# A change to a kernel

A Trainium2 kernel in raw Bass. Each change is traced through the code before it is run; then its result is given, and at the end why.

## The inputs

From the reference program:

~~~python
D_MODEL = 1024
BATCH = 1
SEQ = 512
DEPTH = 1
N_MIXERS = 2
POOL_EXPAND = 2
D_POOL = POOL_EXPAND * D_MODEL
POOL_WINDOWS = (2, 4, 8, 16)
N_POOL_GROUPS = len(POOL_WINDOWS)
POOL_GROUP = D_POOL // N_POOL_GROUPS
HEAD_DIM = 64
N_HEADS = D_MODEL // HEAD_DIM
N_KV = 4
HPG = N_HEADS // N_KV
D_ATT = N_HEADS * HEAD_DIM
D_KV = N_KV * HEAD_DIM
N_BRANCH = 3
CMP_BLOCK = 32
CMP_STRIDE = 16
CMP_HIDDEN = 4 * HEAD_DIM
SEL_BLOCK = 64
SEL_TOPN = 8
WINDOW = 256
Q_BLOCK = 64
NSA_SPLITS = (D_ATT, D_KV, D_KV, D_KV, D_KV, D_KV, D_KV, D_ATT, N_BRANCH * N_HEADS)
NSA_VALUE_SLOTS = (2, 4, 6)
D_NSA_IN = sum(NSA_SPLITS)
N_POOL_LAYERS = (DEPTH + N_MIXERS - 1) // N_MIXERS
N_NSA_LAYERS = DEPTH // N_MIXERS
DN_ALPHA = (2.0 * DEPTH) ** 0.25
DN_BETA = (8.0 * DEPTH) ** -0.25
LN_EPS = 1e-5
NEG_INF = -1e30
FORCE_SCORE = 1e9
CHUNK = 64
MIX_WIDTH = D_MODEL
CONV_W = MIX_WIDTH // 2
LRU_W = MIX_WIDTH - CONV_W
N_CONV_HEADS = 8
N_LRU_HEADS = 8
CONV_HD = CONV_W // N_CONV_HEADS
def setup_inputs(seed=0):
    out = dict(first_inputs(seed))
    for name, value in second_inputs(seed + 1).items():
        if name != "x":
            out[name + "_2"] = value
    return out
def setup_inputs(seed=0):
    import zlib
    import numpy as np
    out = dict(_drawn_inputs(seed))
    spreads = {}
    factors = {'pool_scale': 8.0,
     'norm1_g_2': 5.534,
     'conv_b_b_2': 3.409,
     'b_r_2': 21.672,
     'b_i_2': 8.0,
     'gn_a_2': 52.439,
     'gn_b_2': 59.463,
     'norm2_g_2': 25.721,
     'final_g_2': 25.55}
    for name, (base, spread) in spreads.items():
        noise = np.random.default_rng([zlib.crc32(name.encode()), seed]).standard_normal(out[name].shape)
        drawn = base * np.exp(spread * noise) if base else spread * noise
        out[name] = __import__('jax').numpy.asarray(drawn.astype(out[name].dtype))
    for name, factor in factors.items():
        out[name] = (out[name] * factor).astype(out[name].dtype)
    return out
~~~

## The kernel

This version passes the check below. Parts that the changes do not touch are left out, as marked.

~~~python
import concourse.bass as bass
from concourse import mybir
from contextlib import ExitStack
P = 128
T = 512
NT = T // P
DM = 1024
KD = DM // P
WINDOWS = (2, 4, 8, 16)
NG = len(WINDOWS)
GC = 4
PAD = 16
# ... lines 13 to 17 left out
NPAIR = 12
ADA_RING = 2
ADA_ACC = 3
WSLOTS = 4
NIN = NG * 8
NWO = 16
NRES = 6
NSEQ = NIN + NWO - NRES
FIRST2 = NIN + NWO
NJ = 4
XR, GR, GCT, XA, GB = range(5)
HEADS = 8
TOPK = 16
NKEYS = 128
DKH = 64
# ... lines 33 to 39 stand in the diff
LOWEST = -3.0e38
C_C, C_SCALE = 0, 8
C_CONVA, C_CONVB = 24, 36
C_CBB, C_BR, C_BI, C_LAM, C_GNA, C_GNB, NPAR = 52, 56, 60, 64, 68, 72, 76
def mixers_and_peer(nc, x, xT, par, ln_g, ln_b, w_in, w_grp, w_out, w_ada, b_ada, norm1, w_in2,
                    w_r, w_i, w_out2, norm2, w_q, keysT, experts, final_g, out):
    f32, u32, f32r = mybir.dt.float32, mybir.dt.uint32, mybir.dt.float32r
    ALU, ACT, AX = mybir.AluOpType, mybir.ActivationFunctionType, mybir.AxisListType
    with ExitStack() as ctx:
        def sb(name, shape, dt=f32):
            return ctx.enter_context(nc.sbuf_tensor(name, shape, dt))
        def sem(name):
            return ctx.enter_context(nc.semaphore(name))
        XRES = (nc.sbuf_base + 31) // 32 * 32
        xres = sb("xres", [P, NT, DM])
        ada = sb("ada", [P, 6, DM])
        LNW = (nc.sbuf_base + 31) // 32 * 32
        lnw = sb("lnw", [P, 2, DM])
        ident = sb("ident", [P, P])
# ... lines 59 to 63 left out
        stats = sb("stats", [P, 17])
        lnst = sb("lnst", [P, NT, 12])
# ... lines 66 to 77 left out
        w_hl = parts("w_hl", 32, WSLOTS - 1, DM)
        w_hl_lnw = nc.alloc_sbuf_tensor_at("w_hl_lnw", [P, 2, DM], f32r, offset=LNW)
        w_hl_top = nc.alloc_sbuf_tensor_at("w_hl_top", [P, 2, DM], f32r, offset=ARENA + 148 * 1024)
# ... lines 81 to 92 left out
        ntmp = view(118.375, DM)
# ... lines 94 to 97 left out
        wres_hl = parts("wres_hl", 76, 4, DM)
        wres2_hl = parts("wres2_hl", 60, NRES - 4, DM)
        h1tmp = view(108, 2 * DM).rearrange("p (a f) -> p a f", a=2)
        junk1 = view(118.375, DM)
        h1T_hl = parts("h1T_hl", 0, KD, T)
        wout2 = view(60, KD * DM).rearrange("p (k f) -> p k f", k=KD)
# ... lines 104 to 108 left out
        xtmp = view(128, DM)
        junk2 = view(151, DM)
        wq = view(0, KD * DM).rearrange("p (k f) -> p k f", k=KD)
        ring = view(32, RING * 2 * DM).rearrange("p (r f) -> p r f", r=RING)
        outb = view(96, DM)
        diag = view(100, RING * P).rearrange("p (r f) -> p r f", r=RING)
        h2 = view(108, (NT + 1) * DM).rearrange("p (t f) -> p t f", t=NT + 1)
        cur = view(132, 2 * NKEYS).rearrange("p (c n) -> p c n", c=2)
        cand = view(133, TOPK * TOPK).rearrange("p (a b) -> p a b", a=TOPK)
        hot = view(134, TOPK * 2 * TOPK).rearrange("p (k c a) -> p k c a", k=TOPK, c=2)
        rest = view(136, 2 * NKEYS)
        gate, dots, acts = (view(137 + 0.125 * i, 2 * TOPK).rearrange("p (e n) -> p e n", e=2) for i in range(3))
        idxf = view(137.5, TOPK)
        keys = view(144, HEADS * NKEYS).rearrange("p (h n) -> p h n", h=HEADS)
        h2T = lnw[:, 0, :].rearrange("p (k f) -> p k f", k=KD)
        qT = ada[:, 0, 0:2 * P].rearrange("p (a t) -> p a t", a=2)
        h2next = ada[:, 1, :]
        h2cur = ada[:, 2, :]
        fing = ada[:, 3, :]
# ... lines 128 to 135 left out
        def raw_of(n):
            if NSEQ <= n < FIRST2:
                i = n - NSEQ
                return view((76 + 8 * i if i < 4 else 60 + 8 * (i - 4)) + 4, DM)
            r = n % WSLOTS
            if r < WSLOTS - 1:
                return view(32 + 8 * r + 4, DM)
            return lnw[:, 1, :] if n < NSEQ else view(152, DM)
# ... lines 144 to 151 left out
        def ada_bank(p):
            if p >= PAIR0[NG]:
                return ps[6 + p - PAIR0[NG]]
            g = max(g for g in range(NG) if PAIR0[g] <= p)
            return ps[4 + p - PAIR0[g]]
        topv = sb("topv", [P, 2, TOPK])
        topi = sb("topi", [P, 2, TOPK], u32)
        topf = sb("topf", [P, 2, TOPK])
        best = sb("best", [P, TOPK])
        bpos = sb("bpos", [P, TOPK], u32)
        ab = sb("ab", [P, TOPK, 2], u32)
        abf = sb("abf", [P, TOPK, 2])
        iota16 = sb("iota16", [P, TOPK])
        top1 = sb("top1", [P, 1])
        esum = sb("esum", [P, 1])
        idx = sb("idx", [P, 2, TOPK], u32)
        ps = [ctx.enter_context(nc.psum_tensor(f"ps{i}", [P, T], f32)) for i in range(8)]
# ... lines 169 to 180 left out
        bd_in, keys_in, wout2_in, wq_in, fing_in = map(sem, ("bd_in", "keys_in", "wout2_in", "wq_in", "fing_in"))
# ... lines 182 to 202 left out
        cx_ready, yb_ready, ya_ready, yT_ready = map(sem, ("cx_ready", "yb_ready", "ya_ready", "yT_ready"))
        v_ready = sem("v_ready")
        tanh_ready = sem("tanh_ready")
        om_ready, om_root = sem("om_ready"), sem("om_root")
        var_ready, row_ready, root_ready = sem("var_ready"), sem("row_ready"), sem("root_ready")
        rn_ready = sem("rn_ready")
        h2n_ready = sem("h2n_ready")
        y2_mm, y2_read, h2_ready, h2_tr, h2T_ready = map(
            sem, ("y2_mm", "y2_read", "h2_ready", "h2_tr", "h2T_ready"))
        q_mm, q_copied, score_mm, score_ready = map(sem, ("q_mm", "q_copied", "score_mm", "score_ready"))
        arr = [sem(f"arr{r}") for r in range(RING)]
        slot_free = sem("slot_free")
        pool_go = sem("pool_go")
        vec_go = sem("vec_go")
        best_ready, exp_ready, idx_ready = map(sem, ("best_ready", "exp_ready", "idx_ready"))
# ... lines 218 to 223 stand in the diff
        @block.sync
        def _(sp):
            def load_chunk(n):
                if n < NSEQ:
                    if n >= WSLOTS:
                        sp.wait_ge(w_mm, n - WSLOTS + 1)
                elif n >= FIRST2 + WSLOTS:
                    sp.wait_ge(w_mm, mm_count(n - WSLOTS))
                if n < NIN:
                    src = w_in[n // 8, n % 8, :, :]
                elif n < FIRST2:
                    src = w_out[n - NIN, :, :]
                else:
                    src = w_in2[(n - FIRST2) // 5, (n - FIRST2) % 5, :, :]
# ... lines 238 to 250 left out
            for t in range(NT):
# ... lines 252 to 263 left out
            sp.wait_ge(yout_mm, NT)
            load_chunk(FIRST2 + WSLOTS - 1)
            sp.wait_ge(bd_zero, 2)
            for e in range(2):
                r = slice(64 * e, 64 * e + 64)
                sp.dma_start(bdr[r, :, r], w_r[e, :, :, :]).then_inc(bd_in, 16)
                sp.dma_start(bdi[r, :, r], w_i[e, :, :, :]).then_inc(bd_in, 16)
            sp.dma_start(keys.rearrange("p h n -> p (h n)"), keysT).then_inc(keys_in, 16)
            for n in range(FIRST2 + WSLOTS, FIRST2 + 5 * NJ):
                load_chunk(n)
                if n == FIRST2 + 6:
                    sp.wait_ge(h1_tr, NT)
# ... lines 276 to 278 left out
            sp.wait_ge(h2_ready, NT)
            sp.dma_start(fing, row_on_all(final_g)).then_inc(fing_in, 16)
            with sp.Fori(0, NT, 1) as t:
                for half in range(2):
                    sp.wait_ge(out_ready, 2 * t + half + 1)
                    c = slice(half * T, (half + 1) * T)
                    sp.dma_start(out[bass.ds(t * P, P), c], outb[:, c]).then_inc(out_stored, 16)
                sp.wait_ge(out_stored, 32 * t + 32)
                sp.sem_inc(outb_free, 1)
        @block.gpsimd
        def _(pool):
            nc.gpsimd.memset(ident[:, :], 0.0).then_inc(consts, 1)
            nc.gpsimd.memset(ones[:, :], 1.0).then_inc(consts, 1)
            nc.gpsimd.iota(iota16[:, :], pattern=[[1, TOPK]], base=0, channel_multiplier=0,
# ... lines 293 to 296 left out
            nc.gpsimd.affine_select(out=ident[:, :], in_=ident[:, :], compare_op=ALU.not_equal, fill=1.0,
# ... lines 298 to 311 left out
            for n in range(6):
                pool.dma_start(ada[:, n, :], row_on_all(b_ada[n * DM:(n + 1) * DM])).then_inc(bada_in, 16)
# ... lines 314 to 322 left out
            pool.wait_ge(yout_mm, NT)
# ... lines 324 to 326 left out
            with pool.Fori(0, STEPS // 2, 1) as i:
                for e in range(2):
                    pool.wait_ge(idx_ready, 2 * i + e + 1)
                    pool.sem_inc(pool_go, 1)
                    for n in range(TOPK):
                        pool.wait_ge(slot_free, 2 * TOPK * i + TOPK * e + n + 1)
                        pool.sem_inc(pool_go, 1)
                        nc.gpsimd.indirect_dma_start(
                            ring[:, n % RING, :], None, experts,
                            bass.IndirectOffsetOnAxis(ap=idx[:, e, n:n + 1], axis=0)).then_inc(arr[n % RING], 16)
        @block.tensor
        def _(pe):
            mm = nc.tensor.matmul
# ... lines 340 to 343 left out
            def chunk_mm(dst, w, x_hl, tok=slice(0, T), x_ready=None):
                for k in range(KD):
# ... lines 346 to 348 left out
                    last = split_mm(dst[:, tok], (w[:, 0, c], w[:, 1, c]), (x_hl[:, k, 0, tok], x_hl[:, k, 1, tok]),
                                    k == 0, k == KD - 1)
                if tok.stop == T:
                    last.then_inc(w_mm, 1)
# ... lines 353 to 358 left out
            for g in range(NG):
# ... lines 360 to 368 left out
                for d in range(GC):
                    for c in range(GC):
# ... lines 371 to 373 left out
                        last = split_mm(ps[d][:, :], (wgrp_hi[:, c, f], wgrp_lo[:, c, f]),
                                        (pooled_hi[:, c, :], pooled_lo[:, c, :]), c == 0, c == GC - 1)
                    last.then_inc(grp_mm, 1)
# ... lines 377 to 379 left out
            def wout_mm(c, t, first, final):
                bank = ps[4 * (c // 8) + t]
                w = hl_of(NIN + c)
                for i in range(2):
                    k, f = 2 * (c % 8) + i, slice(i * T, (i + 1) * T)
                    tok = slice(t * P, (t + 1) * P)
                    last = split_mm(bank[:, :], (yin_hi[:, k, tok], yin_lo[:, k, tok]), (w[:, 0, f], w[:, 1, f]),
                                    first and i == 0, final and i == 1)
                return last
            for c in range(NWO - NRES):
# ... lines 390 to 397 left out
                for t in range(NT):
                    if c == 0:
                        pe.wait_ge(yin_ready, NKP - NT + t + 1)
                    last = wout_mm(c, t, c % 8 == 0, c == 7)
                last.then_inc(w_mm, 1)
            for t in range(NT):
                for c in range(NWO - NRES, NWO):
                    if t == 0:
                        pe.wait_ge(lo_ready, NIN + c + 1)
                    last = wout_mm(c, t, False, c == NWO - 1)
                last.then_inc(yout_mm, 1)
            def transpose_h1(t):
                pe.wait_ge(h1_ready, t + 1)
                for k in range(KD):
                    bank = ps[t] if k < 4 else ps[4 + t]
                    last = nc.tensor.transpose(bank[:, (k % 4) * P:(k % 4 + 1) * P],
                                               h1tmp[:, t % 2, k * P:(k + 1) * P], ident[:, :])
                last.then_inc(h1_tr, 1)
            for t in range(NT - 1):
# ... lines 417 to 419 left out
            for s in (XR, GR):
                pe.wait_ge(lo_ready, first + s + 1)
                chunk_mm(ps[s], hl_of(first + s), h1T_hl, slice(0, T // 2))
            transpose_h1(NT - 1)
            def head_means(n):
# ... lines 425 to 427 left out
                mm(ps[7][:, :], lhsT=headmean[:, :], rhs=(sqb if n % 2 == 0 else sqa)[:, 0:T],
                   start=True, stop=True).then_inc(norm_mm, 1)
            pe.wait_ge(h1_lo, 2 * NT)
            read_by = {XR: xr_copied, GR: gg_ready, GCT: gc_copied, XA: v_ready, GB: ya_ready}
            for j in range(NJ):
                for s in range(5):
# ... lines 434 to 437 left out
                    chunk_mm(ps[s], hl_of(n), h1T_hl, slice(T // 2 if n < first + 2 else 0, T))
# ... lines 439 to 442 left out
                    if s == GR:
# ... lines 444 to 447 left out
                        mm(ps[5][:, :], lhsT=bdr[:, j, :], rhs=cx[:, 0:T], start=True, stop=True).then_inc(gates_mm, 1)
                        mm(ps[6][:, :], lhsT=bdi[:, j, :], rhs=cx[:, 0:T], start=True, stop=True).then_inc(gates_mm, 1)
            def wout2_mm(t, half, early):
                for n, k in enumerate(k for k in range(KD) if (k % NJ < NJ - 1) == early):
                    last = mm(ps[2 * t + half][:, :], lhsT=yT[:, k, t * P:(t + 1) * P],
                              rhs=wout2[:, k, half * T:(half + 1) * T], start=early and n == 0,
                              stop=not early and n == 1)
                if not early:
                    last.then_inc(y2_mm, 1)
# ... lines 457 to 471 left out
            def transpose_h2(src, bank):
                for k in range(KD):
                    last = nc.tensor.transpose(ps[bank + k // 4][:, (k % 4) * P:(k % 4 + 1) * P],
                                               src[:, k * P:(k + 1) * P], ident[:, :])
                last.then_inc(h2_tr, 1)
            def query(h, bank):
                for k in range(KD):
                    last = mm(ps[bank][:, 0:P], lhsT=wq[:, k, (h % HEADS) * P:(h % HEADS + 1) * P],
                              rhs=h2T[:, k, :], start=(k == 0), stop=(k == KD - 1))
                last.then_inc(q_mm, 1)
            def score(h, bank):
                for c in range(2):
                    r = slice(DKH * c, DKH * c + DKH)
                    last = mm(ps[bank + c][:, 0:NKEYS], lhsT=qT[r, h % 2, :], rhs=keys[r, h % HEADS, :],
                              start=True, stop=True)
                last.then_inc(score_mm, 1)
            pe.wait_ge(h2_ready, 1)
            transpose_h2(h2[:, 0, :], 0)
# ... lines 490 to 495 left out
            score(0, 6)
            pe.sem_inc(slot_free, EARLY)
# ... lines 498 to 500 left out
            score(1, 2)
# ... lines 502 to 504 left out
            pe.wait_ge(score_ready, 2)
            for half in range(2):
                for early in (True, False):
                    wout2_mm(3, half, early)
            pe.wait_ge(y2_mm, 2 * NT)
            pe.sem_inc(slot_free, RING - EARLY)
            pe.wait_ge(y2_read, NT)
            pe.sem_inc(tile_read, 2)
            pe.wait_ge(vconsts, 2)
            with pe.Fori(0, NT, 1) as t:
                pe.wait_ge(tile_read, 2 * t + 2)
                for e in range(HEADS):
                    h = e + 2
                    for n in range(TOPK):
                        pe.wait_ge(diag_ready, t * (HEADS * TOPK) + TOPK * e + n + 1)
                        for half in range(2):
                            last = mm(ps[half][:, :], lhsT=diag[:, n % RING, :],
                                      rhs=ring[:, n % RING, DM + half * T:DM + (half + 1) * T],
                                      start=(e == 0 and n == 0), stop=(e == HEADS - 1 and n == TOPK - 1))
                            if e == HEADS - 1 and n == TOPK - 1 and half == 0:
                                last.then_inc(tile_mm, 1)
                        last.then_inc(slot_free, 1)
                        if n == 1:
# ... lines 528 to 538 stand in the diff
        def _(act):
            def hi_part(n):
                act.wait_ge(*raw_arrival(n))
                nc.scalar.copy(hl_of(n)[:, 0, :], raw_of(n)).then_inc(hi_ready, 1)
            hi_part(0)
            for k in range(KD):
                act.wait_ge(xT_in[k // 2], 16)
                nc.scalar.copy(xT_hl[:, k, 0, :], xT_s[:, k, :]).then_inc(x_hi, 1)
            hi_part(1)
            act.wait_ge(par_in, 16)
            nc.scalar.activation(cact[:, :], pars[:, C_C:C_C + KD], ACT.Silu).then_inc(cact_ready, 1)
            act.wait_ge(vconsts, 1)
            def grp_hi_parts(g, *chunks):
                for c in chunks:
                    act.wait_ge(grp_arr, 16 * g + 16)
                    if g:
                        act.wait_ge(grp_mm, GC * g)
                    nc.scalar.copy(wgrp_hi[:, c, :], wgrp[:, c, :]).then_inc(grp_hi, 1)
                    act.wait_ge(m_ready, GC * g + c + 1)
                    nc.scalar.copy(pooled_hi[:, c, :], pooled[:, c, :]).then_inc(grp_hi, 1)
            for g in range(NG):
                for s in range(GC):
# ... lines 561 to 564 left out
                    nc.scalar.copy(upad[:, s, PAD:], ps[s][:, :]).then_inc(u_ready, 1)
                    if g == 0 and s == 1:
                        act.wait_ge(lam_one, 1)
                        nc.scalar.activation(lscr[:, 0, :], lscr[:, 0, :], ACT.Exp, scale=-1.0).then_inc(lam_exp, 1)
# ... lines 569 to 571 left out
                for s in range(GC):
# ... lines 573 to 580 left out
                    nc.scalar.activation(zs[:, s, :], ps[GC + s][:, :], ACT.Silu).then_inc(z_ready, 1)
            def yin_hi_part(c):
                act.wait_ge(yin_ready, c + 1)
                nc.scalar.copy(yin_hi[:, c, :], yin[:, c, :]).then_inc(yin_hi_ready, 1)
# ... lines 585 to 591 left out
            def root_of_squares(row, junk, nth):
                act.wait_ge(row_ready, nth)
                nc.scalar.activation(junk, row, ACT.Square, accum_out=stats[:, 14:15])
                act.drain()
                nc.scalar.activation(stats[:, 14:15], stats[:, 14:15], ACT.Sqrt, scale=1.0 / DM,
                                     bias=stats[:, 15:16]).then_inc(root_ready, 1)
            def h1_hi_part(t):
                act.wait_ge(h1_tr, t + 1)
                for b in range(2):
                    k, tok = slice(4 * b, 4 * b + 4), slice(t * P, (t + 1) * P)
                    nc.scalar.copy(h1T_hl[:, k, 0, tok],
                                   ps[4 * b + t][:, :].rearrange("p (k f) -> p k f", k=4)).then_inc(h1_hi, 1)
            for t in range(NT):
                if t == NT - 1:
# ... lines 606 to 608 left out
                nc.scalar.activation(stats[:, 13:14], stats[:, 13:14], ACT.Sqrt,
                                     bias=stats[:, 16:17]).then_inc(root_ready, 1)
                root_of_squares(xres[:, t, :], junk1, t + 1)
            for t in range(NT - 2, NT):
# ... lines 613 to 615 left out
            def head_root(n):
# ... lines 617 to 619 left out
                nc.scalar.activation(rn[:, 0:T], ps[7][:, :], ACT.Sqrt, bias=stats[:, 15:16]).then_inc(rn_ready, 1)
# ... lines 621 to 623 left out
            for j in range(NJ):
                act.wait_ge(w_mm, NSEQ + 5 * j + XR + 1)
                nc.scalar.copy(xrp[:, 3:3 + T], ps[XR][:, :]).then_inc(xr_copied, 1)
# ... lines 627 to 633 left out
                nc.scalar.activation(gg[:, 0:T], ps[GR][:, :], ACT.Gelu).then_inc(gg_ready, 1)
                if j:
                    head_root(2 * j - 1)
                for n, (dst, bias) in enumerate(((rt, C_BR), (iu, C_BI))):
                    act.wait_ge(gates_mm, 2 * j + n + 1)
                    nc.scalar.activation(dst[:, 0:T], ps[5 + n][:, :], ACT.Sigmoid,
                                         bias=pars[:, bias + j:bias + j + 1]).then_inc(sig_ready, 1)
                act.drain()
                nc.scalar.activation(rt[:, 0:T], rt[:, 0:T], ACT.Tanh,
                                     scale=lrate[:, j:j + 1]).then_inc(tanh_ready, 1)
                act.wait_ge(w_mm, NSEQ + 5 * j + GCT + 1)
                nc.scalar.copy(gcs[:, 0:T], ps[GCT][:, :]).then_inc(gc_copied, 1)
# ... lines 646 to 660 left out
            def copy_h2T(nth, bank):
                act.wait_ge(h2_tr, nth)
                for b in range(2):
                    nc.scalar.copy(h2T[:, 4 * b:4 * b + 4, :],
                                   ps[bank + b][:, :].rearrange("p (k f) -> p k f", k=4)).then_inc(h2T_ready, 1)
            def copy_q(h, bank, nth):
                act.wait_ge(q_mm, nth)
                nc.scalar.copy(qT[:, h % 2, :], ps[bank][:, 0:P]).then_inc(q_copied, 1)
            def copy_score(bank, nth):
                act.wait_ge(score_mm, nth)
                for c in range(2):
                    nc.scalar.copy(cur[:, c, :], ps[bank + c][:, 0:NKEYS]).then_inc(score_ready, 1)
            root_of_squares(xres[:, 0, :], junk2, NT + 1)
            copy_h2T(1, 0)
            root_of_squares(xres[:, 1, :], junk2, NT + 2)
            copy_q(0, 0, 1)
            copy_score(6, 1)
            copy_q(1, 1, 2)
            act.wait_ge(best_ready, 1)
            nc.scalar.activation(best[:, :], best[:, :], ACT.Exp, accum_out=esum[:, :]).then_inc(exp_ready, 1)
            act.wait_ge(idx_ready, 1)
            copy_score(2, 2)
# ... lines 683 to 709 stand in the diff
            for b in (upad[:, :, 0:PAD], wa[:, 0:PAD], wb[:, 0:PAD]):
                nc.vector.memset(b, 0.0)
            nc.vector.memset(stats[:, 15:16], EPS)
            nc.vector.memset(stats[:, 16:17], LN_EPS)
            nc.vector.memset(headmean[:, :], 0.0)
            dve.drain()
            for e in range(2):
                r = slice(64 * e, 64 * e + 64)
                nc.vector.memset(headmean[r, r], 1.0 / 64)
            dve.drain()
            dve.sem_inc(vconsts, 1)
            def lo_part(n):
                dve.wait_ge(hi_ready, n + 1)
                tt(hl_of(n)[:, 1, :], raw_of(n), hl_of(n)[:, 0, :].bitcast(f32), ALU.subtract).then_inc(lo_ready, 1)
            lo_part(0)
            for k in range(KD):
                dve.wait_ge(x_hi, k + 1)
                tt(xT_hl[:, k, 1, :], xT_s[:, k, :], xT_hl[:, k, 0, :].bitcast(f32), ALU.subtract).then_inc(x_lo, 1)
            lo_part(1)
            dve.wait_ge(consts, 5)
            nc.vector.reciprocal(invcnt[:, :], invcnt[:, :])
# ... lines 731 to 733 left out
            ts(lscr[:, 1, :], lam, -1.0, None, ALU.mult)
            dve.drain()
            tt(lscr[:, 0, :], lam, lscr[:, 1, :], ALU.max).then_inc(lam_one, 1)
            dve.drain()
            ts(lscr[:, 1, :], lscr[:, 1, :], 0.0, None, ALU.max)
            def lam_tail(part):
                if part == 0:
                    dve.wait_ge(lam_exp, 1)
                    ts(lscr[:, 0, :], lscr[:, 0, :], 1.0, None, ALU.add).then_inc(lam_one, 1)
                if part == 1:
                    dve.wait_ge(lam_ln, 1)
                    tt(lrate[:, :], lscr[:, 0, :], lscr[:, 1, :], ALU.add)
                    dve.drain()
                    ts(lrate[:, :], lrate[:, :], -4.0, None, ALU.mult).then_inc(lrate_ready, 1)
            def ada_half(b):
# ... lines 749 to 752 left out
                for k in range(ADA_K):
                    w, ck = adaring[:, b % ADA_RING, k, :], cact[:, ADA_K * (b % 2) + k:ADA_K * (b % 2) + k + 1]
                    if b % 2 == 0 and k == 0:
                        last = ts(dst, w, ck, None, ALU.mult)
                    else:
                        dve.drain()
                        last = stt(dst, w, ck, dst, ALU.mult, ALU.add)
                last.then_inc(ada_acc, 1)
            def ada_add(p):
                dve.wait_ge(acc_mm, p + 1)
                q, c = p // 2, slice(p % 2 * ADA_W, (p % 2 + 1) * ADA_W)
                dst = ada[:, q, c]
                dve.wait_ge(bada_in, 96)
                last = tt(dst, ada_bank(p)[:, :], dst, ALU.add)
                if q in (1, 4):
                    dve.wait_ge(ntmp_in, 16 if q == 1 else 32)
                    dve.drain()
                    last = stt(dst, dst, 1.0, ntmp[:, c], ALU.add, ALU.mult)
                last.then_inc(ada_added, 1)
            def window(g, s):
# ... lines 773 to 776 left out
                for i in range(g + 1):
                    dst = wa if i % 2 == 0 else wb
                    tt(dst[:, PAD:], src[:, PAD:], src[:, PAD - shift:PAD + T - shift], ALU.add)
# ... lines 780 to 784 left out
                stt(pooled[:, s, :], src[:, PAD:], 1.0 / w, upad[:, s, PAD:], ALU.mult, ALU.subtract)
                tt(other[:, PAD:PAD + w - 1], src[:, PAD:PAD + w - 1], invcnt[:, 0:w - 1], ALU.mult)
                dve.drain()
                tt(pooled[:, s, 0:w - 1], other[:, PAD:PAD + w - 1], upad[:, s, PAD:PAD + w - 1],
                   ALU.subtract).then_inc(m_ready, 1)
            def yin_lo_part(c):
                dve.wait_ge(yin_hi_ready, c + 1)
                tt(yin_lo[:, c, :], yin[:, c, :], yin_hi[:, c, :].bitcast(f32), ALU.subtract).then_inc(yin_lo_ready, 1)
            def split_grp(g, c):
                for n, (dst, src, hi) in enumerate(((wgrp_lo, wgrp, wgrp_hi), (pooled_lo, pooled, pooled_hi))):
                    dve.wait_ge(grp_hi, 2 * GC * g + 2 * c + n + 1)
                    last = tt(dst[:, c, :], src[:, c, :], hi[:, c, :].bitcast(f32), ALU.subtract)
                last.then_inc(grp_lo, 1)
            def gated(g, d):
# ... lines 799 to 801 left out
                stt(yin[:, c, :], ps[d][:, :], pars[:, C_SCALE + c:C_SCALE + c + 1], zs[:, d, :],
                    ALU.mult, ALU.mult).then_inc(yin_ready, 1)
# ... lines 804 to 848 left out
            def first_half(t):
                row = xres[:, t, 0:T]
# ... lines 851 to 853 left out
            dve.wait_ge(x_in, 16 * NT)
# ... lines 855 to 861 left out
            def inverse_root(col, nth):
                dve.wait_ge(root_ready, nth)
                nc.vector.reciprocal(stats[:, col:col + 1], stats[:, col:col + 1])
                dve.drain()
            def h1_lo_part(t):
                for b in range(2):
                    dve.wait_ge(h1_hi, 2 * t + b + 1)
                    k, tok = slice(4 * b, 4 * b + 4), slice(t * P, (t + 1) * P)
                    tt(h1T_hl[:, k, 1, tok], ps[4 * b + t][:, :].rearrange("p (k f) -> p k f", k=4),
                       h1T_hl[:, k, 0, tok].bitcast(f32), ALU.subtract).then_inc(h1_lo, 1)
            dve.wait_ge(ln_in, 32)
            for t in range(NT):
                dve.wait_ge(yout_mm, t + 1)
                row, h1 = xres[:, t, :], h1tmp[:, t % 2, :]
                stt(row[:, T:], row[:, T:], ALPHA, ps[4 + t][:, :], ALU.mult, ALU.add)
                dve.drain()
                nc.vector.bn_stats(lnst[:, t, 6:12], row[:, T:])
                dve.drain()
                nc.vector.bn_aggr(stats[:, 12:14],
                                  lnst[:, t, :].rearrange("p (a b) -> p a b", a=2)).then_inc(var_ready, 1)
                dve.drain()
                if t == NT - 1:
                    h1_lo_part(0)
                stt(row, row, stats[:, 12:13], lnw[:, 0, :], ALU.subtract, ALU.mult)
                inverse_root(13, 2 * t + 1)
                stt(row, row, stats[:, 13:14], lnw[:, 1, :], ALU.mult, ALU.add).then_inc(row_ready, 1)
# ... lines 888 to 890 left out
                tt(h1, row, ada[:, 1, :], ALU.mult)
                if t == NT - 1:
                    h1_lo_part(1)
                inverse_root(14, 2 * t + 2)
                stt(h1, h1, stats[:, 14:15], ada[:, 0, :], ALU.mult, ALU.add).then_inc(h1_ready, 1)
            for t in range(NT - 2, NT):
# ... lines 897 to 900 left out
            dve.sem_inc(pads2, 1)
            def par(col, j):
                return pars[:, col + j:col + j + 1]
            def head_norm(n):
# ... lines 905 to 907 left out
                nc.vector.reciprocal(rn[:, 0:T], rn[:, 0:T])
                dve.drain()
                stt(yT[:, k, :], y[:, 0:T], par(gn, j), rn[:, 0:T], ALU.mult, ALU.mult).then_inc(yT_ready, 1)
# ... lines 911 to 913 left out
            for j in range(NJ):
# ... lines 915 to 919 left out
                ts(c, xrp[:, 0:T], pars[:, w:w + 1], par(C_CBB, j), ALU.mult, ALU.add)
                for k in range(1, 4):
                    dve.drain()
                    last = stt(c, xrp[:, k:k + T], pars[:, w + k:w + k + 1], c, ALU.mult, ALU.add)
                last.then_inc(cx_ready, 1)
# ... lines 925 to 932 left out
                ts(d, th, -1.0, 1.0, ALU.mult, ALU.add)
                tt(u, u, c, ALU.mult)
                dve.drain()
                nc.vector.reciprocal(d, d)
                dve.drain()
                stt(a, th, 1.0, d, ALU.add, ALU.mult)
                stt(o, th, -2.0, d, ALU.mult, ALU.mult)
                dve.drain()
                stt(o, a, 1.0, o, ALU.add, ALU.mult)
                dve.drain()
                ts(o, o, 0.0, None, ALU.max).then_inc(om_ready, 1)
# ... lines 944 to 946 left out
                tt(vp[:, 2:2 + T], gcs[:, 0:T], ps[XA][:, :], ALU.mult).then_inc(v_ready, 1)
# ... lines 948 to 950 left out
                ts(ca, vp[:, 0:T], pars[:, w:w + 1], None, ALU.mult)
                for k in range(1, 3):
                    dve.drain()
                    stt(ca, vp[:, k:k + T], pars[:, w + k:w + k + 1], ca, ALU.mult, ALU.add)
                next_lo(5 * j + 6)
                dve.wait_ge(om_root, j + 1)
                tt(u, u, o, ALU.mult)
                dve.drain()
                nc.vector.tensor_tensor_scan(h, a, u, 0.0, ALU.mult, ALU.add)
                dve.drain()
                dve.wait_ge(gg_ready, j + 1)
                tt(y, y, h, ALU.mult).then_inc(yb_ready, 1)
                dve.wait_ge(w_mm, NSEQ + 5 * j + GB + 1)
                tt(ca, ca, ps[GB][:, :], ALU.mult).then_inc(ya_ready, 1)
            head_norm(2 * NJ - 2)
            head_norm(2 * NJ - 1)
            def make_h2(t):
                dve.wait_ge(y2_mm, 2 * t + 2)
                row, hrow = xres[:, t, :], h2[:, t, :]
                dve.drain()
                for half in range(2):
                    c = slice(half * T, (half + 1) * T)
                    last = tt(xtmp[:, c], ps[2 * t + half][:, :], ada[:, 2, c], ALU.mult)
                last.then_inc(y2_read, 1)
                dve.drain()
                tt(row, row, xtmp, ALU.add).then_inc(row_ready, 1)
                dve.drain()
                tt(hrow, row, ada[:, 4, :], ALU.mult)
                inverse_root(14, 2 * NT + t + 1)
                stt(hrow, hrow, stats[:, 14:15], ada[:, 3, :], ALU.mult, ALU.add).then_inc(h2_ready, 1)
# ... lines 981 to 1091 stand in the diff
    import concourse.bacc as bacc
    from concourse.bass_utils import run_bass_kernel_spmd
    a = {k: np.asarray(v) for k, v in inputs.items()}
    def channels(v):
        v = v.reshape(-1, v.shape[-1] // P, P)
        return v.transpose(2, 1, 0).reshape(P, -1)
    def k_major(w):
        return w.reshape(-1, P, w.shape[-1]).transpose(1, 0, 2).reshape(P, -1)
    w_in = a["pool_w_in"][0].reshape(KD, P, 2, NG, GC, P)
    w_in = w_in.transpose(3, 2, 4, 1, 0, 5).reshape(NG, 2 * GC, P, DM)
    w_in2 = a["w_in_2"][0].reshape(KD, P, 5, NJ, P)
    w_in2 = w_in2[:, :, [3, 4, 1, 2, 0]].transpose(3, 2, 1, 0, 4).reshape(NJ, 5, P, DM)
    w_ada = a["w_ada_2"][0].reshape(2, ADA_K, P, NPAIR, ADA_W).transpose(3, 0, 2, 1, 4).reshape(2 * NPAIR, P, ADA_K * ADA_W)
    arrays = {
        "x": a["x"][0],
# ... lines 1107 to 1115 left out
        "w_out": a["pool_w_out"][0].reshape(8, 2, P, 2, T).transpose(3, 0, 2, 1, 4).reshape(NWO, P, DM),
# ... lines 1117 to 1123 left out
        "keysT": a["sub_keys_2"][0].transpose(1, 3, 0, 2).reshape(P, HEADS * NKEYS),
# ... lines 1125 to 1133 left out
    args.append(nc.dram_tensor("out_x", (T, DM), mybir.dt.float32, kind="ExternalOutput").ap())
# ... lines 1135 to 1137 left out
~~~

## The check

Each version is built for the chip and then run in the instruction-level simulator with its race detector on. The run must end, and the outputs must be finite and agree with the reference within bounds. A version can fail by a data race, a semaphore race, a deadlock, NaN or inf, wrong values, a read of memory that it has not written, or a refusal by the build. The simulator fills memory that was never written with NaN and refuses most reads of bytes that still belong to an earlier tile. The race detector takes semaphore waits and drains, with what follows from them, as order. Queue order serves between TensorE's matmuls and transposes, except in the row-tile case below; on another engine it does not order a compute instruction's write after an earlier compute instruction's read, whatever the distance. It also counts as data races, when nothing orders them, two engines on one PSUM bank and 32-partition quadrant, reads included; two matmuls from different row tiles of one tiling mode into one bank and quadrant; and two Pool instructions in which different Q7 cores both read or both write the same 16 partitions, the cores being counted from each operand's start partition. A wait on an engine's compute instruction covers its earlier compute instructions. Most reads of SBUF or PSUM bytes last written under another tensor's name are refused, padding included.

## Change 1, to the kernel above

~~~diff
--- before.py
+++ after.py
@@ -33,7 +33,7 @@
 RING = 8
 EARLY = 3
 STEPS = NT * HEADS
-BATCH = 2
+SLOTS = HEADS * TOPK
 LN_EPS = 1e-5
 EPS = 1e-6
 ALPHA = 2.0 ** 0.25
@@ -218,6 +218,8 @@
         dots_done, gelu_done, diag_ready = map(sem, ("dots_done", "gelu_done", "diag_ready"))
         tile_mm, tile_read = sem("tile_mm"), sem("tile_read")
         out_ready, out_stored, outb_free = sem("out_ready"), sem("out_stored"), sem("outb_free")
+        def score_out(h, c):
+            return ps[6 + c][:, h % 2 * NKEYS:(h % 2 + 1) * NKEYS]
         block = ctx.enter_context(nc.Block())
         def row_on_all(row):
             return row.rearrange("(a n) -> a n", a=1).to_broadcast([P, DM])
@@ -528,11 +530,15 @@
                             if h == HEADS:
                                 pe.wait_ge(h2T_ready, 2 * t + 4)
                             query(h, 2 + h % 2)
-                        if n == 5:
+                        if n == 4:
                             pe.wait_ge(q_copied, HEADS * t + h + 1)
                             pe.wait_ge(score_ready, 2 * HEADS * t + 2 * (h - 1))
-                            score(h, 4 + 2 * (h % 2))
-                        if n == 7 and h == HEADS - 1:
+                            for c in range(2):
+                                r = slice(DKH * c, DKH * c + DKH)
+                                last = mm(score_out(h, c), lhsT=qT[r, h % 2, :], rhs=keys[r, h % HEADS, :],
+                                          start=True, stop=True)
+                            last.then_inc(score_mm, 1)
+                        if n == 5 and h == HEADS - 1:
                             pe.wait_ge(h2n_ready, t + 1)
                             transpose_h2(h2next, 2)
         @block.scalar
@@ -683,27 +689,33 @@
             root_of_squares(xres[:, 2, :], junk2, NT + 3)
             root_of_squares(xres[:, 3, :], junk2, NT + 4)
             act.wait_ge(vconsts, 2)
-            with act.Fori(0, NT, 1) as t:
-                for e in range(HEADS):
-                    step, h = t * HEADS + e, e + 2
-                    for b in range(TOPK // BATCH):
-                        act.wait_ge(dots_done, step * TOPK + BATCH * (b + 1))
-                        nc.scalar.activation(acts[:, e % 2, BATCH * b:BATCH * (b + 1)],
-                                             dots[:, e % 2, BATCH * b:BATCH * (b + 1)], ACT.Gelu).then_inc(gelu_done, 1)
-                        if b == 1:
-                            copy_q(h, 2 + h % 2, HEADS * t + h + 1)
-                        if b == 2 and h == HEADS - 2:
-                            act.wait_ge(h2_tr, t + 1)
-                            nc.scalar.copy(h2next, h2[:, t + 1, :]).then_inc(h2n_ready, 1)
-                        if b == 3:
-                            act.wait_ge(best_ready, step + 2)
-                            nc.scalar.activation(best[:, :], best[:, :], ACT.Exp,
-                                                 accum_out=esum[:, :]).then_inc(exp_ready, 1)
-                            act.wait_ge(idx_ready, step + 2)
-                            copy_score(4 + 2 * (h % 2), HEADS * t + h + 1)
-                        if b == 5 and h == HEADS - 1:
-                            copy_h2T(t + 2, 2)
-                root_of_squares(outb, junk2, 2 * NT + 1 + t)
+            def act_step(step, parity, switch=None):
+                for n in range(TOPK):
+                    act.wait_ge(dots_done, step * TOPK + n + 1)
+                    nc.scalar.activation(acts[:, parity, n:n + 1], dots[:, parity, n:n + 1], ACT.Gelu).then_inc(gelu_done, 1)
+                    if n == 3:
+                        copy_q(parity, 2 + parity, step + 3)
+                        act.wait_ge(best_ready, step + 2)
+                        nc.scalar.activation(best[:, :], best[:, :], ACT.Exp, accum_out=esum[:, :]).then_inc(exp_ready, 1)
+                    if n == 6:
+                        act.wait_ge(score_mm, step + 3)
+                        for c in range(2):
+                            nc.scalar.copy(cur[:, c, :], score_out(parity, c)).then_inc(score_ready, 1)
+                    if n == 9 and switch is not None:
+                        copy_h2T(switch + 2, 2)
+            act_step(0, 0)
+            act_step(1, 1)
+            with act.Fori(0, NT - 1, 1) as t:
+                act.wait_ge(h2_tr, t + 1)
+                nc.scalar.copy(h2next, h2[:, t + 1, :]).then_inc(h2n_ready, 1)
+                for e in range(2, HEADS + 2):
+                    act_step(t * HEADS + e, e % 2, t if e == HEADS - 3 else None)
+                root_of_squares(outb, junk2, t + 2 * NT + 1)
+            act.wait_ge(h2_tr, NT)
+            nc.scalar.copy(h2next, h2[:, NT, :]).then_inc(h2n_ready, 1)
+            for e in range(2, HEADS):
+                act_step((NT - 1) * HEADS + e, e % 2, NT - 1 if e == HEADS - 3 else None)
+            root_of_squares(outb, junk2, 3 * NT)
         @block.vector
         def _(dve):
             tt, ts, stt = nc.vector.tensor_tensor, nc.vector.tensor_scalar, nc.vector.scalar_tensor_tensor
@@ -981,111 +993,146 @@
             make_h2(0)
             make_h2(1)
             cf = cand.rearrange("p a b -> p (a b)")
-            def choose(part, to):
-                dve.drain()
-                if part < 2:
-                    c = part
+            def key_piece(c, piece):
+                dve.drain()
+                if piece == 0:
                     nc.vector.max(topv[:, c, 0:8], cur[:, c, :])
                     dve.drain()
                     nc.vector.max_index(topi[:, c, 0:8], topv[:, c, 0:8], cur[:, c, :])
+                if piece == 1:
                     nc.vector.match_replace(rest[:, 0:NKEYS], topv[:, c, 0:8], cur[:, c, :], LOWEST)
                     dve.drain()
                     nc.vector.max(topv[:, c, 8:16], rest[:, 0:NKEYS])
-                    dve.drain()
+                if piece == 2:
                     nc.vector.max_index(topi[:, c, 8:16], topv[:, c, 8:16], rest[:, 0:NKEYS])
                     dve.drain()
                     ts(topf[:, c, :], topi[:, c, :], float(NKEYS) if c == 0 else 1.0, None, ALU.mult)
-                if part == 2:
+            def pair_piece(piece):
+                dve.drain()
+                if piece == 0:
                     tt(cand, topv[:, 0, :].unsqueeze(2).to_broadcast([P, TOPK, TOPK]),
                        topv[:, 1:2, :].to_broadcast([P, TOPK, TOPK]), ALU.add)
                     dve.drain()
                     nc.vector.max(best[:, 0:8], cf)
+                if piece == 1:
+                    nc.vector.max_index(bpos[:, 0:8], best[:, 0:8], cf)
+                if piece == 2:
+                    nc.vector.match_replace(rest, best[:, 0:8], cf, LOWEST)
                     dve.drain()
-                    nc.vector.max_index(bpos[:, 0:8], best[:, 0:8], cf)
-                    nc.vector.match_replace(rest, best[:, 0:8], cf, LOWEST)
-                if part == 3:
                     nc.vector.max(best[:, 8:16], rest)
-                    dve.drain()
+                if piece == 3:
                     nc.vector.max_index(bpos[:, 8:16], best[:, 8:16], rest)
                     nc.vector.tensor_copy(top1[:, :], best[:, 0:1])
-                    dve.drain()
+                if piece == 4:
+                    ts(best[:, :], best[:, :], top1[:, 0:1], None, ALU.subtract).then_inc(best_ready, 1)
                     ts(ab[:, :, 0], bpos[:, :], 4, None, ALU.logical_shift_right)
                     ts(ab[:, :, 1], bpos[:, :], TOPK - 1, None, ALU.bitwise_and)
-                    ts(best[:, :], best[:, :], top1[:, 0:1], None, ALU.subtract).then_inc(best_ready, 1)
                     dve.drain()
                     nc.vector.tensor_copy(abf[:, :, :], ab[:, :, :])
-                if part == 4:
+            def index_piece(piece, to):
+                dve.drain()
+                if piece == 0:
                     tt(hot, abf[:, :, :].unsqueeze(3).to_broadcast([P, TOPK, 2, TOPK]),
                        iota16[:, :].unsqueeze(1).unsqueeze(1).to_broadcast([P, TOPK, 2, TOPK]), ALU.is_equal)
-                    dve.drain()
+                if piece == 1:
                     tt(hot, hot, topf[:, :, :].unsqueeze(1).to_broadcast([P, TOPK, 2, TOPK]), ALU.mult)
-                    dve.drain()
+                if piece == 2:
                     nc.vector.tensor_reduce(idxf, hot.rearrange("p k c a -> p k (c a)"), AX.X, ALU.add)
-                    dve.drain()
+                if piece == 3:
                     nc.vector.tensor_copy(idx[:, to, :], idxf).then_inc(idx_ready, 1)
-                if part == 5:
-                    nc.vector.reciprocal(esum[:, :], esum[:, :])
-                    dve.drain()
-                    ts(gate[:, to, :], best[:, :], esum[:, 0:1], None, ALU.mult)
-                    dve.drain()
+            def gate_piece(to):
+                nc.vector.reciprocal(esum[:, :], esum[:, :])
+                dve.drain()
+                ts(gate[:, to, :], best[:, :], esum[:, 0:1], None, ALU.mult)
+                dve.drain()
             dve.wait_ge(score_ready, 2)
-            for part in range(5):
-                choose(part, 0)
+            for c in range(2):
+                for piece in range(3):
+                    key_piece(c, piece)
+            for piece in range(5):
+                pair_piece(piece)
+            for piece in range(4):
+                index_piece(piece, 0)
             dve.wait_ge(exp_ready, 1)
-            choose(5, 0)
+            gate_piece(0)
             make_h2(2)
             dve.wait_ge(score_ready, 4)
-            choose(0, 1)
-            choose(1, 1)
+            for c in range(2):
+                for piece in range(3):
+                    key_piece(c, piece)
             make_h2(3)
             nc.vector.memset(h2[:, NT, :], 0.0)
+            pair_piece(0)
+            pair_piece(1)
             dve.drain()
             dve.sem_inc(vconsts, 1)
             dve.sem_inc(outb_free, 1)
             nc.vector.tensor_copy(h2cur, h2[:, 0, :])
             dve.drain()
-            beside = {0: 2, 1: 3, 2: 4, 4: 5, 5: 0, 6: 1}
-            with dve.Fori(0, NT, 1) as t:
-                with dve.Fori(0, HEADS // 2, 1) as i:
-                    for e in range(2):
-                        step = t * HEADS + i * 2 + e
-                        for b in range(TOPK // BATCH):
-                            for n in range(BATCH * b, BATCH * (b + 1)):
-                                dve.wait_ge(arr[n % RING], step * (16 * TOPK // RING) + 16 * (n // RING + 1))
-                                urow = ring[:, n % RING, 0:DM]
-                                nc.vector.tensor_tensor_reduce(
-                                    out=urow, in0=urow, in1=h2cur, scale=1.0, scalar=0.0, op0=ALU.mult,
-                                    op1=ALU.add, accum_out=dots[:, e, n:n + 1]).then_inc(dots_done, 1)
-                            if b in beside:
-                                part = beside[b]
-                                if part == 0:
-                                    dve.wait_ge(score_ready, 2 * step + 6)
-                                    dve.sem_inc(vec_go, 1)
-                                if part == 5:
-                                    dve.wait_ge(exp_ready, step + 2)
-                                    dve.sem_inc(vec_go, 1)
-                                choose(part, 1 - e)
-                            dve.wait_ge(gelu_done, step * (TOPK // BATCH) + b + 1)
-                            for n in range(BATCH * b, BATCH * (b + 1)):
-                                ts(diag[:, n % RING, :], ident[:, :], acts[:, e, n:n + 1], gate[:, e, n:n + 1],
-                                   ALU.mult, ALU.mult).then_inc(diag_ready, 1)
-                dve.wait_ge(fing_in, 16)
-                dve.wait_ge(outb_free, t + 1)
-                for half in range(2):
-                    if half == 0:
+            def output(t, piece):
+                c = slice(piece % 2 * T, (piece % 2 + 1) * T)
+                if piece < 2:
+                    if piece == 0:
+                        dve.wait_ge(outb_free, t + 1)
+                        dve.sem_inc(vec_go, 1)
                         dve.wait_ge(tile_mm, t + 1)
                     else:
-                        dve.wait_ge(slot_free, (t + 1) * (HEADS * TOPK) + RING)
-                    c = slice(half * T, (half + 1) * T)
-                    tt(outb[:, c], ps[half][:, :], ada[:, 5, c], ALU.mult).then_inc(tile_read, 1)
+                        dve.wait_ge(slot_free, (t + 1) * SLOTS + RING)
+                    tt(outb[:, c], ps[piece][:, :], ada[:, 5, c], ALU.mult).then_inc(tile_read, 1)
+                elif piece < 4:
                     dve.drain()
                     last = tt(outb[:, c], outb[:, c], xres[:, t, c], ALU.add)
-                last.then_inc(row_ready, 1)
+                    if piece == 3:
+                        last.then_inc(row_ready, 1)
+                else:
+                    if piece == 4:
+                        dve.wait_ge(fing_in, 16)
+                        inverse_root(14, t + 3 * NT + 1)
+                    stt(outb[:, c], outb[:, c], stats[:, 14:15], fing[:, c], ALU.mult, ALU.mult).then_inc(out_ready, 1)
+            beside = {(0, 1): (0, 1), (0, 7): (2,), (0, 15): (3,), (1, 7): (4,), (1, 15): (5,)}
+            def two_steps(s0, done=None):
+                for e in range(2):
+                    step = s0 + e
+                    for n in range(TOPK):
+                        dve.wait_ge(arr[n % RING], step * (16 * TOPK // RING) + 16 * (n // RING + 1))
+                        urow = ring[:, n % RING, 0:DM]
+                        nc.vector.tensor_tensor_reduce(
+                            out=urow, in0=urow, in1=h2cur, scale=1.0, scalar=0.0, op0=ALU.mult,
+                            op1=ALU.add, accum_out=dots[:, e, n:n + 1]).then_inc(dots_done, 1)
+                        if n < 3:
+                            pair_piece(n + 2)
+                        elif n < 7:
+                            index_piece(n - 3, 1 - e)
+                        elif n == 7:
+                            dve.wait_ge(exp_ready, step + 2)
+                            dve.sem_inc(vec_go, 1)
+                            gate_piece(1 - e)
+                        else:
+                            if n == 8:
+                                dve.wait_ge(score_ready, 2 * step + 6)
+                                dve.sem_inc(vec_go, 1)
+                            if n < 14:
+                                key_piece((n - 8) // 3, (n - 8) % 3)
+                            else:
+                                pair_piece(n - 14)
+                        dve.wait_ge(gelu_done, step * TOPK + n + 1)
+                        ts(diag[:, n % RING, :], ident[:, :], acts[:, e, n:n + 1], gate[:, e, n:n + 1],
+                           ALU.mult, ALU.mult).then_inc(diag_ready, 1)
+                        if done is not None:
+                            for piece in beside.get((e, n), ()):
+                                output(done, piece)
+            two_steps(0)
+            with dve.Fori(0, NT - 1, 1) as t:
+                with dve.Fori(0, HEADS // 2 - 1, 1) as i:
+                    two_steps(t * HEADS + i * 2 + 2)
+                dve.drain()
                 nc.vector.tensor_copy(h2cur, h2[:, t + 1, :])
-                inverse_root(14, 3 * NT + 1 + t)
-                for half in range(2):
-                    c = slice(half * T, (half + 1) * T)
-                    stt(outb[:, c], outb[:, c], stats[:, 14:15], fing[:, c], ALU.mult, ALU.mult).then_inc(out_ready, 1)
+                dve.drain()
+                two_steps(t * HEADS + HEADS, done=t)
+            with dve.Fori(0, HEADS // 2 - 1, 1) as i:
+                two_steps(i * 2 + (NT - 1) * HEADS + 2)
+            for piece in range(6):
+                output(NT - 1, piece)
 _OUT = (1, T, DM)
 def kernel(**inputs):
     import numpy as np
~~~

### Trace

1. The diff in order:
 - Constants: `BATCH` goes and `SLOTS = HEADS * TOPK` = 128 comes.
 - `score_out(h, c)`: a 128-column half of bank 6+c, chosen by h%2.
 - PE: the score moves to n=4 and goes to banks 6 and 7 (formerly 4 to 7). The h2next transpose moves to n=5.
 - ACT: one Gelu per slot. `copy_q` and Exp run at n=3, the score copy at n=6 and `copy_h2T` at n=9. Steps are regrouped as 0, 1, then 2..9 per trip, then 26..31, with `root_of_squares(outb, ...)` after each group.
 - DVE: `choose` is cut into pieces placed at n=0..15. The output of tile t is spread over the two steps after it through `beside`.

2. Constants. `gelu_done` now rises 16 per step. DVE waits `step * TOPK + n + 1`, and ACT increments once per n. At step 0 n=0 both give 1, at step 9 n=7 both give 152, and at step 31 n=15 both give 512. `SLOTS` is used only in `(t + 1) * SLOTS + RING`, which is 136 for t=0: 8 initial credits plus 128 releases. The counts agree.

3. Banks 6 and 7. Both parities now share these banks, so can PE write step s's score while ACT still reads step s-1's? PE waits `q_copied, HEADS * t + h + 1`, which is s+3. That increment comes from `copy_q(parity, 2 + parity, step + 3)` at ACT n=3 of step s, after the n=6 copies of step s-1 on the same engine. The wait covers those earlier reads. The PSUM page of the Trainium skill makes the bank and quadrant the unit of collision, and this wait separates the accesses. The c=0 and c=1 row tiles go to different banks. Before the loop, `pe.wait_ge(y2_read, NT)` closes the old readers of banks 6 and 7.

4. Banks 2 and 3. For t=0, e=5 (h=7), PE writes the transposes at n=5, after waiting at n=4 for `q_copied` of h=7, which covers h=6 as well. ACT reads them at n=9 of e=5 with `h2_tr` = t+2. PE's next write, query h=8 at e=6, waits `h2T_ready` 2t+4: 2 at the start plus 2 per tile. The `h2next` copy waits `h2_tr` t+1, so the prior transpose has read it. The source `h2[:, NT, :]` is zeroed before `vconsts` reaches 2. These accesses are ordered.

5. `cur`, `best` and `idx`. ACT overwrites `cur` at step s n=6 after `dots_done` 16s+7, which follows DVE's key pieces at n=8..13 of step s-1. `score_ready` after step s is 4+2(s+1) = 2s+6, the value DVE awaits at n=8. `best_ready` rises at n=2 (piece 4), ACT's Exp runs at n=3, and DVE waits `exp_ready` s+2 at n=7. The next write of `best` is at n=14, after the gate's drain. `idx[:, 1 - e]` is written at n=6. Its former gathers belong to step s-1, whose `arr` counts DVE has all awaited. `topf` is read at n=4 and rewritten from n=10. Every piece except the gate opens with a drain, and the gate's first operation follows the Exp wait. No unordered pair appears here.

6. `h2cur` and the step partition. DVE runs 0,1; then for t=0 steps 2..7, the copy of `h2[:, 1, :]`, and steps 8,9 with done=0. For t=2 these are 18..23, then 24,25; finally 26..31. The switches fall at 8, 16 and 24, as required, with drains on both sides of the copy.

7. Output pieces 0 and 1. At step 8, after the diag of n=1, DVE waits `outb_free` 1, `tile_mm` 1 and `slot_free` 136. PE finishes tile 0 from diags already issued in steps 0..7, so these waits are met. PE's next trip waits `tile_read` 2t+2 = 4 for t=1; the initial 2 plus pieces 0 and 1 give 4. There is no cycle. Gathers ahead of PE fill only the free ring slots, and slots 0 and 1 of step 8 need releases from step 7.

8. Output pieces 2 and 3. At step 8, n=7 and n=15, DVE drains and adds `xres`. Piece 3 increments `row_ready`. Previous count: NT from the first stage plus NT from `make_h2`, 8 in all; piece 3 makes it 9. ACT's `root_of_squares(outb, junk2, t + 2 * NT + 1)` asks for 9 at t=0. The count matches; where ACT issues it remains to be placed.

9. Output piece 4. `beside` has `(1, 7): (4,)`, so inside `two_steps(8, done=0)` it falls in step 9, after the diag of n=7. It calls `inverse_root(14, t + 3 * NT + 1)`, waiting `root_ready` >= 13. The printed increments before that are two per tile in the first stage (8) and four from `root_of_squares(xres[:, t, :], junk2, ...)`, which is 12. The `make_h2` waits 2*NT+t+1, that is 9..12, agree with this numbering. The thirteenth is the `outb` root on ACT.

10. When does ACT issue that root? The loop is `for e in range(2, HEADS + 2): act_step(t * HEADS + e, ...)`, followed by `root_of_squares(outb, ...)`. For t=0, e runs 2..9, so steps 2..9 finish first, with all sixteen Gelus of step 9. At step 9 n=8, ACT waits `dots_done` >= 9*16+9 = 153. DVE, stopped after n=7, has produced 9*16+8 = 152. The dot for n=8 comes after `output(done, piece)` in the same DVE program.

11. Can anything else break the wait? DVE needs `root_ready` 13, which only ACT's later instruction gives. ACT needs `dots_done` 153, which only DVE's later instruction gives. Both queues are in order: the PSUM page states strict FIFO for ScalarE and VectorE. PE waits for the diag of n=8 in step 9 and Pool waits for slots; neither increments the two semaphores. The cycle closes on every schedule at t=0, and the left-out lines hold nothing after this point on either engine.

12. Remaining places. The last group on ACT, steps 26..31 then the root for 3*NT, matches `output(NT - 1, piece)` run after all steps, so it would have been ordered. SP's stores wait `out_ready` as before. Per-slot Gelu on one column is a legal ACT operand.

13. Ranking. The bank sharing, the in-place `best` and the index buffers hold up under their waits. The crossing between DVE step 9 n=7 and ACT step 9 n=8 is certain and comes in the first loop trip, before any output is stored. The forecast is a hang, with ACT at `dots_done` 153 and DVE at `root_ready` 13.

Verdict before the run: it deadlocks (chance of passing: 3 in 100).

### Result

The version deadlocked.

~~~text
DeadlockException: Deadlock detected!
simulate(): machine quiescent with 15 timeline(s) still parked — deadlock:
  Core 0: DVE waits for ACT, ACT waits for DVE.
  The program has branches, so an instruction said to be still to come may never run.
  Core 0: DVE is stuck at I-7227 (Reciprocal, kernel.py:876): root_ready (Sem179) is 12 and must be >= 13. ACT I-4872 (Activation, kernel.py:602) would add 1, but comes 19 instructions after I-4838, where ACT is stuck; 1 more instruction would add to it.
  Core 0: ACT is stuck at I-4838 (Activation, kernel.py:695): dots_done (Sem205) is 152 and must be >= 153. DVE I-7838 (ISA, kernel.py:1099) adds 1 on each pass of its loop, and DVE is stuck in that loop at I-7227; 95 more instructions would add to it.
  Core 0: PE is stuck at I-2998 (Matmult, kernel.py:523): diag_ready (Sem207) is 152 and must be >= 153. DVE I-6599 (TensorScalarPtr, kernel.py:1119) adds 1 on each pass of its loop, and DVE is stuck in that loop at I-7227; 95 more instructions would add to it.
  Core 0: SP is stuck at I-7703 (FusedRegOps, just before kernel.py:287): out_ready (Sem210) is 0 and must be >= 1. DV
~~~

## Trying a fix

Steps 9 to 11 found this: DVE holds root_ready 12 and needs 13 inside step 9, while ACT holds dots_done 152 and needs 153 before its `outb` root. PE's diag_ready 152 follows. The root must precede step 9 on ACT; its row_ready comes in step 8.

~~~diff
--- before.py
+++ after.py
@@ -710,6 +710,7 @@
                 nc.scalar.copy(h2next, h2[:, t + 1, :]).then_inc(h2n_ready, 1)
                 for e in range(2, HEADS + 2):
+                    if e == HEADS + 1:
+                        root_of_squares(outb, junk2, t + 2 * NT + 1)
                     act_step(t * HEADS + e, e % 2, t if e == HEADS - 3 else None)
-                root_of_squares(outb, junk2, t + 2 * NT + 1)
             act.wait_ge(h2_tr, NT)
             nc.scalar.copy(h2next, h2[:, NT, :]).then_inc(h2n_ready, 1)
~~~

After step 8 ACT waits for row_ready 9, which piece 3 gives behind the last diag of step 8. DVE has all its Gelus for that, so root_ready 13 arrives before n=7 of step 9. Counts stay 9 to 12 and 13 to 16, and the final group already matches. The order of accesses to outb and stats column 14 is kept by the same waits. The risk left is a fault after step 9, which the deadlock hid. Chance of passing: 87 in 100.

The patched version passed the check.

The run confirms that the cycle is gone and that no later fault stops the check; the patched version was not run on a chip. The patch cures the fault and keeps the spread output. "The root must precede step 9 on ACT" is too strong: it has to precede the Gelu of slot 8 in that step. The place chosen puts the first Gelus of step 9 behind the root, and with them the diags that wait for them. The last group, with its output after all steps, needs no mending.

## Why change 1 failed

An engine whose queue is strict FIFO, as the Trainium skill's PSUM page states for ScalarE and VectorE, reaches an increment only after every wait in front of it. Two such engines hang when each one's missing increment stands behind its own wait. Before the change the root also followed the tile's last Gelu, but DVE ran the output after all of that tile's dots, so nothing crossed. A chip would hang too (not run).

The trace in hindsight. Step 1 slips twice, without effect on the verdict: 128 of the 512 columns are a quarter of bank 6+c, not a half, and no `outb` root follows the group of steps 0 and 1. Steps 9 to 11 hold and decided it. The message's `out_ready` of 0 agrees with step 13 that nothing was stored. Step 11's remark on left-out lines is not needed: both engines' loops are printed in the diff. The bank and buffer orders of steps 3 to 5 also stand in the patched version, which confirms them for the simulator only.

To carry over. When work that waits on another engine is moved from after a loop into its steps, find where the other engine issues the matching increment and check that no wait before it needs something this engine issues only after its own wait.
